# Rounding of the projection and value weights to their high parts shared between GpSimd and ScalarE

A Trainium2 kernel in raw Bass, reviewed for correctness before it was run.

## The reference

~~~python
import jax
import jax.numpy as jnp
from jax import lax
import numpy as np
D_MODEL = 1024
BATCH = 1
SEQ = 1024
DEPTH = 2
GRID_W = 64
CTX_LEN = 256
HEAD_DIM = 64
ATT_WIDTH = D_MODEL // 2
ATT_HEADS = ATT_WIDTH // HEAD_DIM
LRU_WIDTH = D_MODEL // 2
LRU_BLOCKS = 8
LRU_BLOCK = LRU_WIDTH // LRU_BLOCKS
LRU_CONV = 4
LRU_PAD = (2, 1)
LRU_C = 8.0
IN_WIDTH_EVEN = 3 * ATT_WIDTH + 2 * LRU_WIDTH
WIN_ROWS_MAX = 8
WIN_COLS = 16
Q_ROWS = 2
SC_WIDTH = D_MODEL
SC_CONV = 3
SC_PAD = (1, 1)
FFN_HIDDEN = ((8 * D_MODEL + 3 * 256 - 1) // (3 * 256)) * 256
N_EVEN = (DEPTH + 1) // 2
N_ODD = DEPTH // 2
EPS = 1e-6
kernel_name = "hybrid_na_rglru_shortconv_dit"
def rmsnorm(x, g):
    xf = x.astype(jnp.float32)
    y = xf * lax.rsqrt(jnp.mean(xf * xf, axis=-1, keepdims=True) + EPS)
    return (y * g.astype(jnp.float32)).astype(x.dtype)
def adaln(cond, w, b):
    m = jax.nn.silu(cond) @ w + b
    return jnp.split(m[..., None, :], 6, axis=-1)
def modulate(x, shift, scale):
    return x * (1 + scale) + shift
def dwconv(x, w, pad):
    ch = x.shape[-1]
    return lax.conv_general_dilated(x, w[:, None, :].astype(x.dtype), window_strides=(1,),
                                    padding=[pad], dimension_numbers=("NWC", "WIO", "NWC"),
                                    feature_group_count=ch)
def swiglu(h, w_gu, w_down):
    gt, up = jnp.split(h @ w_gu, 2, axis=-1)
    return (jax.nn.silu(gt) * up) @ w_down
def linear_scan(a, b, h0, reverse):
    if reverse:
        b = b.at[:, -1].add(a[:, -1] * h0)
    else:
        b = b.at[:, 0].add(a[:, 0] * h0)
    def combine(l, r):
        return l[0] * r[0], r[0] * l[1] + r[1]
    _, h = lax.associative_scan(combine, (a, b), reverse=reverse, axis=1)
    return h
def rglru_coeffs(xc, w_r, b_r, w_i, b_i, lam):
    bsz, s, _ = xc.shape
    xb = xc.reshape(bsz, s, LRU_BLOCKS, LRU_BLOCK)
    f32 = jnp.float32
    r = jax.nn.sigmoid(jnp.einsum("bsgi,gij->bsgj", xb, w_r.astype(f32)).reshape(bsz, s, LRU_WIDTH) + b_r.astype(f32))
    i = jax.nn.sigmoid(jnp.einsum("bsgi,gij->bsgj", xb, w_i.astype(f32)).reshape(bsz, s, LRU_WIDTH) + b_i.astype(f32))
    log_a = -LRU_C * r * jax.nn.softplus(-lam.astype(f32))
    return jnp.exp(log_a), jnp.sqrt(-jnp.expm1(2.0 * log_a)) * (i * xc)
def bidir_rglru(xl, xc, w_r, b_r, w_i, b_i, lam, ctx_out):
    xl32 = xl.astype(jnp.float32)
    xc32 = xc.astype(jnp.float32)
    lat, con = [], []
    for d, rev in enumerate((False, True)):
        a_c, u_c = rglru_coeffs(xc32, w_r[d], b_r[d], w_i[d], b_i[d], lam[d])
        h_c = linear_scan(a_c, u_c, jnp.zeros_like(xc32[:, 0]), rev)
        h0 = h_c[:, 0] if rev else h_c[:, -1]
        a_l, u_l = rglru_coeffs(xl32, w_r[d], b_r[d], w_i[d], b_i[d], lam[d])
        lat.append(linear_scan(a_l, u_l, h0, rev))
        con.append(h_c)
    yl = (lat[0] + lat[1]).astype(xl.dtype)
    yc = (con[0] + con[1]).astype(xc.dtype) if ctx_out else None
    return yl, yc
def neighbourhood_attention(q, k, v, k_ctx, v_ctx, rpb):
    bsz, s, nh, dh = q.shape
    rows = s // GRID_W
    wr = min(WIN_ROWS_MAX, rows)
    qg = (q * (dh ** -0.5)).reshape(bsz, rows, GRID_W, nh, dh)
    kg = k.reshape(bsz, rows, GRID_W, nh, dh)
    vg = v.reshape(bsz, rows, GRID_W, nh, dh)
    row_start = jnp.clip(jnp.arange(rows) - wr // 2, 0, rows - wr)
    row_idx = row_start[:, None] + jnp.arange(wr)
    col_start = jnp.clip(jnp.arange(GRID_W) - WIN_COLS // 2, 0, GRID_W - WIN_COLS)
    col_idx = col_start[:, None] + jnp.arange(WIN_COLS)
    dc = col_idx - jnp.arange(GRID_W)[:, None] + (WIN_COLS - 1)
    n_keys_win = wr * WIN_COLS
    def block(i):
        r0 = i * Q_ROWS
        qb = lax.dynamic_slice_in_dim(qg, r0, Q_ROWS, axis=1)
        ridx = lax.dynamic_slice_in_dim(row_idx, r0, Q_ROWS, axis=0)
        kw = jnp.take(jnp.take(kg, ridx, axis=1), col_idx, axis=3)
        vw = jnp.take(jnp.take(vg, ridx, axis=1), col_idx, axis=3)
        dr = ridx - (r0 + jnp.arange(Q_ROWS))[:, None] + (WIN_ROWS_MAX - 1)
        bias = rpb[:, dr[:, None, :, None], dc[None, :, None, :]]
        s_win = jnp.einsum("bqjhd,bqrjchd->bhqjrc", qb, kw) + bias[None]
        s_ctx = jnp.einsum("bqjhd,bnhd->bhqjn", qb, k_ctx)
        logits = jnp.concatenate([s_win.reshape(s_win.shape[:4] + (n_keys_win,)), s_ctx], axis=-1)
        p = jax.nn.softmax(logits.astype(jnp.float32), axis=-1).astype(v.dtype)
        p_win = p[..., :n_keys_win].reshape(s_win.shape)
        p_ctx = p[..., n_keys_win:]
        return (jnp.einsum("bhqjrc,bqrjchd->bqjhd", p_win, vw)
                + jnp.einsum("bhqjn,bnhd->bqjhd", p_ctx, v_ctx))
    out = lax.map(block, jnp.arange(rows // Q_ROWS))
    return jnp.moveaxis(out, 0, 1).reshape(bsz, s, nh * dh)
def context_attention(q, k, v):
    s = jnp.einsum("bnhd,bmhd->bhnm", q, k) * (q.shape[-1] ** -0.5)
    p = jax.nn.softmax(s.astype(jnp.float32), axis=-1).astype(v.dtype)
    out = jnp.einsum("bhnm,bmhd->bnhd", p, v)
    return out.reshape(out.shape[0], out.shape[1], -1)
def hybrid_mixer(hl, hc, w_in, w_out, conv_w, conv_b, lru_wr, lru_br, lru_wi, lru_bi, lru_lam, rpb, ctx_out):
    splits = [ATT_WIDTH, 2 * ATT_WIDTH, 3 * ATT_WIDTH, 3 * ATT_WIDTH + LRU_WIDTH]
    def heads(t):
        return t.reshape(t.shape[0], t.shape[1], ATT_HEADS, HEAD_DIM)
    q, k, v, xr, gr = jnp.split(hl @ w_in, splits, axis=-1)
    w_q, w_k, w_v, w_x, w_g = jnp.split(w_in, splits, axis=1)
    kc, vc = heads(hc @ w_k), heads(hc @ w_v)
    att = neighbourhood_attention(heads(q), heads(k), heads(v), kc, vc, rpb)
    xr = dwconv(xr, conv_w, LRU_PAD) + conv_b
    xc = dwconv(hc @ w_x, conv_w, LRU_PAD) + conv_b
    rec, rec_c = bidir_rglru(xr, xc, lru_wr, lru_br, lru_wi, lru_bi, lru_lam, ctx_out)
    y = jnp.concatenate([att, rec * jax.nn.gelu(gr)], axis=-1) @ w_out
    if not ctx_out:
        return y, None
    att_c = context_attention(heads(hc @ w_q), kc, vc)
    yc = jnp.concatenate([att_c, rec_c * jax.nn.gelu(hc @ w_g)], axis=-1) @ w_out
    return y, yc
def short_conv_mixer(h, w_in, w_conv, w_out):
    bg, cg, xv = jnp.split(h @ w_in, 3, axis=-1)
    return (bg * dwconv(cg * xv, w_conv, SC_PAD)) @ w_out
def setup_inputs(seed: int = 0) -> dict:
    key = jax.random.key(seed)
    ks = iter(jax.random.split(key, 32))
    D = D_MODEL
    f32 = jnp.float32
    def nrm(shape, s):
        return s * jax.random.normal(next(ks), shape, f32)
    u = jax.random.uniform(next(ks), (N_EVEN, 2, LRU_WIDTH), f32, minval=0.9, maxval=0.999)
    p = u ** (1.0 / LRU_C)
    lam = jnp.log(p) - jnp.log1p(-p)
    return {
        "x": nrm((BATCH, SEQ, D), 1.0),
        "c": nrm((BATCH, D), 1.0),
        "ctx": nrm((BATCH, CTX_LEN, D), 1.0),
        "c_ctx": nrm((D,), 1.0),
        "mod_w": nrm((DEPTH, D, 6 * D), D ** -0.5),
        "mod_b": nrm((DEPTH, 6 * D), 0.02),
        "norm1_g": 1.0 + nrm((DEPTH, D), 0.05),
        "norm2_g": 1.0 + nrm((DEPTH, D), 0.05),
        "ffn_w_gu": nrm((DEPTH, D, 2 * FFN_HIDDEN), D ** -0.5),
        "ffn_w_down": nrm((DEPTH, FFN_HIDDEN, D), FFN_HIDDEN ** -0.5),
        "e_w_in": nrm((N_EVEN, D, IN_WIDTH_EVEN), D ** -0.5),
        "e_w_out": nrm((N_EVEN, ATT_WIDTH + LRU_WIDTH, D), (ATT_WIDTH + LRU_WIDTH) ** -0.5),
        "e_conv_w": nrm((N_EVEN, LRU_CONV, LRU_WIDTH), LRU_CONV ** -0.5),
        "e_conv_b": nrm((N_EVEN, LRU_WIDTH), 0.02),
        "e_lru_wr": nrm((N_EVEN, 2, LRU_BLOCKS, LRU_BLOCK, LRU_BLOCK), LRU_BLOCK ** -0.5),
        "e_lru_br": nrm((N_EVEN, 2, LRU_WIDTH), 0.02),
        "e_lru_wi": nrm((N_EVEN, 2, LRU_BLOCKS, LRU_BLOCK, LRU_BLOCK), LRU_BLOCK ** -0.5),
        "e_lru_bi": nrm((N_EVEN, 2, LRU_WIDTH), 0.02),
        "e_lru_lam": lam,
        "e_rpb": nrm((N_EVEN, ATT_HEADS, 2 * WIN_ROWS_MAX - 1, 2 * WIN_COLS - 1), 0.1),
        "o_w_in": nrm((N_ODD, D, 3 * SC_WIDTH), D ** -0.5),
        "o_conv_w": nrm((N_ODD, SC_CONV, SC_WIDTH), SC_CONV ** -0.5),
        "o_w_out": nrm((N_ODD, SC_WIDTH, D), SC_WIDTH ** -0.5),
        "final_g": 1.0 + nrm((D,), 0.05),
    }
def reference(x, c, ctx, c_ctx, mod_w, mod_b, norm1_g, norm2_g, ffn_w_gu, ffn_w_down,
              e_w_in, e_w_out, e_conv_w, e_conv_b, e_lru_wr, e_lru_br, e_lru_wi, e_lru_bi,
              e_lru_lam, e_rpb, o_w_in, o_conv_w, o_w_out, final_g):
    h, hc = x, ctx
    for l in range(DEPTH):
        even = l % 2 == 0
        ctx_out = any(j % 2 == 0 for j in range(l + 1, DEPTH))
        sh1, sc1, g1, sh2, sc2, g2 = adaln(c, mod_w[l], mod_b[l])
        n_lat = modulate(rmsnorm(h, norm1_g[l]), sh1, sc1)
        if even or ctx_out:
            csh1, csc1, cg1, csh2, csc2, cg2 = adaln(c_ctx, mod_w[l], mod_b[l])
            n_ctx = modulate(rmsnorm(hc, norm1_g[l]), csh1, csc1)
        if even:
            e = l // 2
            y, yc = hybrid_mixer(n_lat, n_ctx, e_w_in[e], e_w_out[e], e_conv_w[e], e_conv_b[e],
                                 e_lru_wr[e], e_lru_br[e], e_lru_wi[e], e_lru_bi[e], e_lru_lam[e],
                                 e_rpb[e], ctx_out)
        else:
            o = l // 2
            y = short_conv_mixer(n_lat, o_w_in[o], o_conv_w[o], o_w_out[o])
            yc = short_conv_mixer(n_ctx, o_w_in[o], o_conv_w[o], o_w_out[o]) if ctx_out else None
        h = h + g1 * y
        h = h + g2 * swiglu(modulate(rmsnorm(h, norm2_g[l]), sh2, sc2), ffn_w_gu[l], ffn_w_down[l])
        if ctx_out:
            hc = hc + cg1 * yc
            hc = hc + cg2 * swiglu(modulate(rmsnorm(hc, norm2_g[l]), csh2, csc2), ffn_w_gu[l], ffn_w_down[l])
    return rmsnorm(h, final_g)
_drawn_inputs = setup_inputs
def setup_inputs(seed=0):
    import zlib
    import numpy as np
    out = dict(_drawn_inputs(seed))
    spreads = {}
    factors = {'norm2_g': 2.744, 'e_lru_br': 8.0, 'e_lru_bi': 8.0, 'e_rpb': 8.0}
    for name, (base, spread) in spreads.items():
        noise = np.random.default_rng([zlib.crc32(name.encode()), seed]).standard_normal(out[name].shape)
        drawn = base * np.exp(spread * noise) if base else spread * noise
        out[name] = jnp.asarray(drawn.astype(out[name].dtype))
    for name, factor in factors.items():
        out[name] = (out[name] * factor).astype(out[name].dtype)
    return out
~~~

## The kernel before

This version passed the check below.

Parts that the change does not touch are left out, as marked.

~~~python
from contextlib import ExitStack
import concourse.bass as bass
from concourse import mybir
ALU = mybir.AluOpType
ACT = mybir.ActivationFunctionType
AX_X = mybir.AxisListType.X
F32 = mybir.dt.float32
F32R = mybir.dt.float32r
P = 128
EPS = 1e-6
FAR = 1e30
GRID = 64
HALF = 512
UNIT = 1024
class Steps:
    def __init__(self, eng, sem):
        self.eng, self.sem, self.n, self.base = eng, sem, 0, 0
    def run(self, ins):
        ins.then_inc(self.sem, 1)
        self.n += 1
        self.eng.wait_ge(self.sem, self.base + self.n)
    def begin_loop(self, i, per):
# ... lines 23 to 26 left out
def backbone(nc, t):
    x, context, out = t["x"], t["ctx"], t["out"]
    _, SEQ, D = x.shape
    CTX = context.shape[1]
    FT = D // P
    TT = SEQ // P
    CT = CTX // P
    KEYS = CTX + SEQ
    LT = t["e_conv_b"].shape[1] // P
    HID = t["ffn_w_down"].shape[1]
    ROUNDS = HID // (2 * P)
    _, HEADS, NR, NC = t["e_rpb"].shape
    MODS = 6
# ... lines 40 to 42 left out
    with es:
        def sem(name):
            return es.enter_context(nc.semaphore(name))
        def keep(name, shape, dt=F32):
            return es.enter_context(nc.sbuf_tensor(name, shape, dt))
        def at(kb, name, shape, dt=F32):
            with ExitStack() as s:
                if kb:
                    s.enter_context(nc.sbuf_tensor("below_" + name, [P, int(kb * 256)], F32))
                return s.enter_context(nc.sbuf_tensor(name, shape, dt))
        h_spill = nc.dram_tensor("h_spill", (P, FT, SEQ), F32, kind="Internal").ap()
        q_spill = nc.dram_tensor("q_spill", (2, LT, P, SEQ), F32, kind="Internal").ap()
        k_spill = nc.dram_tensor("k_spill", (2, LT, P, KEYS), F32, kind="Internal").ap()
        v_spill = nc.dram_tensor("v_spill", (KEYS, LT * P), F32, kind="Internal").ap()
        r_spill = nc.dram_tensor("r_spill", (LT, P, SEQ), F32, kind="Internal").ap()
        z_spill = nc.dram_tensor("z_spill", (HID // P, P, SEQ), F32, kind="Internal").ap()
        COLS = 8
        ROWS = SEQ // GRID
        KINDS = ((0, 2 * COLS), (GRID - 2 * COLS, 2 * COLS), (None, 3 * COLS))
        KIND_AT = (0, 2 * P, 4 * P)
        KIND_ALL = 7 * P
        PITCH = 9
        FIRST_TILE = (3, 0, 6)
        rpb_cols = nc.dram_tensor("rpb_cols", (COLS, PITCH, HEADS, NR * COLS), F32, kind="Internal").ap()
        rpb_full = nc.dram_tensor("rpb_full", (HEADS, P, PITCH * P), F32, kind="Internal").ap()
# ... lines 68 to 163 left out
        WIDE = 24 * ROWS + CTX
# ... lines 165 to 175 left out
        bank = es.enter_context(nc.psum_tensor("bank", [P, 8, HALF], F32))
        bank_f = bank[:, :, :].rearrange("p b n -> p (b n)")
        def w_slot(s):
            return w_hi4[:, s, :], w_lo4[:, s, :]
        def out_slot(j):
            return (o_hi[0][:], o_lo0[:]) if j == 0 else (o_hi[1][:], w_lo4[:, 1, :]) if j == 1 else w_slot((0, 1, 3, 2)[j % 4])
        U_P = 0
        U_V = U_P + 4 * LT
        U_O = U_V + 4
# ... lines 185 to 187 left out
        THEN = ("_then_qk_hi_stored0", "_then_qk_hi_stored1", "_then_qk_lo_stored0", "_then_qk_lo_stored1", "_then_qk_lo_stored2",
# ... lines 189 to 245 left out
        NORMS = ([(h_in, 0, HALF, 0, mods, SH1), (h_in, 1, HALF, 0, mods, SH1), (ctx_t, 0, CTX, 1, mods_ctx, SH1)]
# ... lines 247 to 250 left out
        FIN_GROUP = (4, 5, 2, 4, 5, 4, 5, 4)
        FIN_BANK = (6, 6, 0, 6, 2, 0, 6, 4)
# ... lines 253 to 255 left out
        SPREAD = (0, 1, 5) + (6,) * 8
        PAR = dict(n1=0, n2=16, nf=32, conv_w=40, conv_b=56, br=60, bi=68, lam=76, short_w=84, c=108)
# ... lines 258 to 267 left out
        V_TILES = TT + CT
        V_ORDER = list(range(TT, V_TILES)) + list(range(TT))
        STEPS = TT * HEADS
        BLOCKS = STEPS // 4
# ... lines 272 to 283 left out
        PARTS = ((0, 2), (2, 4), (4, 7))
# ... lines 285 to 295 left out
        GROUPS = ((0, 0), (1, 0), (0, 1), (1, 1), (0, 2), (2, 0), (2, 1), (2, 2), (3, 0), (3, 1))
        PIECES = (1, 3, 5, 6, 7)
        GATE_CHUNKS = ((0, CTX, 2), (CTX, HALF, CTX + 5), (CTX + HALF, HALF, CTX + 5 + HALF))
        def used_p(i, j):
            return s_proj, 10 * i + (5, 4, 8, 10)[j]
        def used_o(j):
            return s_out, j + 1
        EARLY = 4
        FIRST = ((0, 0), (0, 1), (3, 0), (0, 2), (3, 1), (0, 3), (3, 2), (3, 3))
        REST = (1, 2, 4, 5, 6)
        LEAD = ((1, 0), (2, 0), (1, 1), (4, 0), (6, 0), (5, 0))
        MAKE = ((1, 0), (2, 0), (4, 0), (5, 0), (1, 1), (6, 0), (5, 1), (2, 1), (6, 1), (4, 1))
        TOKENS = (1, 2, 4, 6, 5)
        MOVED = {(4, 0): 3, (1, 1): 4, (5, 1): 0, (6, 1): 3}
        F0, S, F1 = range(3)
        PAIRS = (HID // P, 3 * FT // 2, HID // P)
        ROUND = (HID // (2 * P), FT // 2, HID // (2 * P))
        PAIR0 = (0, PAIRS[F0], PAIRS[F0] + PAIRS[S])
        OUT = (2 * FT, 2 * FT + 16 * (ROUND[F0] - 1), 2 * FT + 16 * (ROUND[F0] + ROUND[S] - 2))
        NORM = (N_F0, N_S, N_F1)
        LAST_OUT = (0, OUT[F0] + 16 * (ROUND[F0] - 2), OUT[S] + 16 * (ROUND[S] - 2))
        X_BANK = (0, 3, 4, 5)
        BANKS = ({1: 2, 2: 1, 4: 6, 6: 0, 5: 1}, {1: 7, 2: 6, 4: 2, 5: 0, 6: 1}, {1: 7, 2: 1, 4: 6, 5: 2, 6: 1})
        DOWN_BANK = (0, 3, 4, 5)
# ... lines 320 to 349 left out
        BESIDE = 6
        def slot(st, n, p):
            if p >= BESIDE and n == 5:
                return slot_5[:, 0, :], slot_5[:, 1, :]
# ... lines 354 to 380 left out
        HI, LO = 0, 1
        ACTS = {
# ... lines 383 to 390 left out
        LOW_F = {1: [low_f[:, k, two] for k in range(4)], 2: [low_f[:, 4 + k, two] for k in range(4)],
                 4: [x_rms[:, k, one] for k in range(4)], 5: [x_rms[:, 4 + k, one] for k in range(4)],
                 6: [a22_f[:, 2 + k // 2, k % 2 * HALF:(k % 2 + 1) * HALF] for k in range(4)]}
        SETS = ("abcabcabcab", "acba", "abcabcabcab")
# ... lines 395 to 432 left out
        MACC = 2 + LT * FT
        MOD_AT = ([(0, i) for i in (9, 11, 13, 15)] + [(r, i) for r in range(1, 9) for i in (2, 5, 8, 11, 14)] + [(9, i) for i in (1, 2, 3, 4)])
# ... lines 435 to 442 left out
        def _(sp):
            w_in, w_out = t["e_w_in"][0], t["e_w_out"][0]
            AW = LT * P
            def load_unit(u, parity, src):
                if u >= 2:
                    sp.wait_ge(s_split, u - 1)
                dst = raw[:, parity, :]
                if len(src.shape) == 3:
                    dst = dst.rearrange("p (k m) -> p k m", k=src.shape[1])
                sp.dma_start(dst, src).then_inc(s_raw[parity], 16)
            def column_unit(w, col):
                return w[:, bass.ds(col, P)].rearrange("(k p) m -> p k m", p=P)
# ... lines 455 to 543 left out
            for j in range(4):
                load_unit(U_V + j, j % 2, wv[:, 2 * j:2 * j + 2, 2 * AW:3 * AW])
                if j == 1:
                    for k in range(4, FT):
# ... lines 548 to 615 left out
            def load_pair(st, p, b):
# ... lines 617 to 620 left out
                else:
                    sp.wait_ge(s_wlo, 7 * PAIR0[st])
                sp.dma_start(pair_raw[:, b, :].rearrange("p (k m) -> p k m", m=P), column_unit(weights_in(st), pair_units(st, p)[b])).then_inc(s_raw[b], 16)
            def store_z(st, p, j):
                kind, tile = pair_kind(st, p)
# ... lines 626 to 681 left out
            def load_round(st, r, which=None):
                src = weights_down(st)
                for j, c, h in pieces(st, r):
                    if which is not None and which not in (h, "h" if j == 0 else "w"):
                        continue
                    k = 2 * r + c
                    if j == 0:
                        stored_z(st, k)
                    from_ = (z_spill[k] if j == 0 else src[k * P:(k + 1) * P, :])
                    if h is not None:
                        from_ = from_[:, h * HALF:(h + 1) * HALF]
                    elif j and set_of(st, r) == "b":
                        from_ = from_.rearrange("p (a c) -> p a c", a=2)
                    sp.dma_start(down_operand(st, r, j, c, h)[2], from_).then_inc(s_down[set_of(st, r) + ("" if h is None else str(h))], 16)
            def down_loads(st):
                last = PAIRS[st] - 1
# ... lines 698 to 740 left out
                        load_mod_f(v)
            for st in (F0, S, F1):
                products_loads(st)
                down_loads(st)
                if st == F1:
                    sp.wait_ge(s_out, OUT[F1] + 16 * (ROUND[F1] - 2))
                    sp.dma_start(gain_row[:], bass.AP(tensor=t["final_g"].tensor, offset=0, ap=[[0, P], [1, D]])).then_inc(s_grow, 16)
            for tt in range(TT):
                sp.wait_ge(s_fin, tt + 1)
                sp.dma_start(out[0, tt * P:(tt + 1) * P, :], fin_rows[tt % 4][:]).then_inc(s_store[tt % 4], 16)
            for j in range(4):
                sp.wait_ge(s_store[j], 16 * TT // 4)
        @block.gpsimd
        def _(pool):
            steps = Steps(pool, s_bstep)
            steps.run(nc.gpsimd.memset(ident[:], 0.0))
            nc.gpsimd.affine_select(out=ident[:], in_=ident[:], compare_op=ALU.not_equal, fill=1.0, base=0,
                                    pattern=[[-1, P]], channel_multiplier=1).then_inc(s_ident, 1)
            nc.gpsimd.memset(zero[:], 0.0)
            nc.gpsimd.memset(eps_t[:], EPS).then_inc(s_ident, 1)
            nc.gpsimd.memset(ones[:], 1.0).then_inc(s_ident, 1)
            pool.wait_ge(s_rpb, 16)
            steps.run(nc.gpsimd.memset(rpb_src[:], FAR))
            for to, lo, n in ((0, 0, 23), (24, 8, 23), (55, 7, 16)):
                nc.gpsimd.tensor_scalar(rpb_src[:, to:to + n], rpb_neg[:, lo:lo + n], -1.0, None, ALU.mult).then_inc(s_neg, 1)
            pool.sem_inc(s_rfree, 1)
            pool.wait_ge(s_ident, 3)
            def split(u, slot, parity, free=None):
                w_hi, w_lo = w_slot(slot)
                pool.wait_ge(s_raw[parity], 8 * u + (16 - 8 * parity))
                if free is not None:
                    pool.wait_ge(*free)
                nc.gpsimd.tensor_tensor(w_hi, raw[:, parity, :], ones[:, 0:1].to_broadcast([P, UNIT]),
                                        ALU.mult).then_inc(s_hi, 1)
                pool.wait_ge(s_hi, u + 1)
                nc.gpsimd.tensor_tensor(w_lo, raw[:, parity, :], w_hi, ALU.subtract).then_inc(s_split, 1)
            def store_lru(i):
                pool.wait_ge(s_lru, i + 2)
                nc.gpsimd.dma_start(r_spill[i], lru_q[:, 0, 0:SEQ]).then_inc(s_rst, 16)
                pool.wait_ge(s_rst, 16 * (i + 1))
                pool.sem_inc(s_rfree, 1)
            for j in range(4):
                split(j, j, j % 2)
            pool.wait_ge(s_spill, 16)
            pool.wait_ge(s_norm, 8 * (N_CTX + 1))
            nc.gpsimd.memset(gate_w[:], 0.0).then_inc(s_gwz, 1)
            nc.gpsimd.memset(far_rows[:], FAR).then_inc(s_far, 1)
            for lo, w in ((0, 2), (CTX + 2, 3), (KEYS + 5, 1)):
                nc.gpsimd.memset(x_pad[:, lo:lo + w], 0.0).then_inc(s_pad, 1)
            def split_piece(i, x):
                n, g = 5 * i + x, PIECES[x]
                w = CTX if GROUPS[g][1] == 2 else HALF
                pool.wait_ge(s_projev, 10 * i + 5 + g + 1)
                pool.wait_ge(s_qkh, n + 1)
                nc.gpsimd.tensor_tensor(qk_raw[:, n % 3, 0:w].bitcast(F32R), qk_raw[:, n % 3, 0:w], qk_hi[:, n % 2, 0:w], ALU.subtract).then_inc(s_qkl, 1)
            for i in range(LT):
                split_piece(i, 0)
                split_piece(i, 1)
                if i + 1 < LT:
                    split(4 * i + 4, 0, 0, used_p(i, 0))
                    split(4 * i + 5, 1, 1, used_p(i, 1))
                else:
                    for j in range(2):
                        split(U_V + j, j, j, used_p(i, j))
                for x in (2, 3, 4):
                    split_piece(i, x)
                if i >= 1:
                    store_lru(i - 1)
                for j in (2, 3):
                    split(4 * i + 4 + j if i + 1 < LT else U_V + j, j, j % 2, used_p(i, j))
            store_lru(LT - 1)
            def preset_bias():
                pool.wait_ge(s_v, CT)
                for j, (_, w) in enumerate(KINDS):
                    at_ = KIND_AT[j] + CTX * j + ROWS * w
                    nc.gpsimd.memset(bias_t[:, :, at_:at_ + CTX], 0.0).then_inc(s_preset, 1)
            def split_values(pair):
                for hh in range(2):
                    split_head_values(pair, hh)
            def split_head_values(pair, hh):
                slot = pair % 2
                pool.wait_ge(s_vraw, 16 * (pair + 1))
                if pair >= 2:
                    pool.wait_ge(s_pv, 4 * (pair - 1))
                own, other = (slice(64 * a, 64 * a + 64) for a in (hh, 1 - hh))
                one = ones[:, 0:64].rearrange("p (a c) -> p a c", a=1).to_broadcast([P, V_TILES, 64])
                steps.run(nc.gpsimd.tensor_tensor(v_st[hh][:, slot, :, own], v_raw[:, :, own], one, ALU.mult))
                nc.gpsimd.tensor_tensor(v_st[hh][:, slot, :, other], v_raw[:, :, own], v_st[hh][:, slot, :, own], ALU.subtract).then_inc(s_vp, 1)
                pool.wait_ge(s_vp, 2 * pair + hh + 1)
            def y_ready(g):
                pool.wait_ge(s_fold, g + 1)
                pool.wait_ge(s_invr, g + 1)
                y, rows = block_of(g, y_f), rows_of(g)[0]
                one_row = ones[rows, 0:32].rearrange("p (a c) -> p a c", a=1).to_broadcast([64, ROWS, 32])
                nc.gpsimd.tensor_tensor(y, y, inv_rows[g % 2][rows, :].rearrange("p (r c) -> p r c", c=32), ALU.mult).then_inc(s_yf, 1)
                pool.wait_ge(s_yf, g + 1)
                nc.gpsimd.tensor_tensor(block_of(g, act_hi), y, one_row, ALU.mult).then_inc(s_yh, 1)
                pool.wait_ge(s_yh, g + 1)
                nc.gpsimd.tensor_tensor(block_of(g, act_lo), y, block_of(g, act_hi), ALU.subtract).then_inc(s_yl, 1)
                pool.wait_ge(s_yl, g + 1)
            def lru_low(j):
                pool.wait_ge(s_ylh, j + 1)
                nc.gpsimd.tensor_tensor(act_lo[:, LT + j, :], r_f[:, j, :], act_hi[:, LT + j, :], ALU.subtract).then_inc(s_yll, 1)
                pool.wait_ge(s_yll, j + 1)
            def out_weight(j):
                w_hi, w_lo = out_slot(j)
                pool.wait_ge(s_raw[j % 2], 8 * (U_O + j) + (16 - 8 * (j % 2)))
                if j < 6:
                    pool.wait_ge(*((s_pv, 3 * BLOCKS // 4), (s_min, STEPS - TT), (s_v, V_TILES), (s_pv, BLOCKS - 1),
                                   (s_pv, BLOCKS - 1), used_o(1))[j])
                else:
                    pool.wait_ge(*used_o(j - 4))
                nc.gpsimd.tensor_tensor(w_hi, raw[:, j % 2, :], ones[:, 0:1].to_broadcast([P, UNIT]),
                                        ALU.mult).then_inc(s_hi, 1)
                pool.wait_ge(s_hi, U_O + j + 1)
                nc.gpsimd.tensor_tensor(w_lo, raw[:, j % 2, :], w_hi, ALU.subtract).then_inc(s_split, 1)
                pool.wait_ge(s_split, U_O + j + 1)
            preset_bias()
# ... lines 859 to 870 left out
            def operand_low(st, n, p):
                at_, (high, low) = operand_at(st, n, p), slot(st, n, p)
                if p < EARLY and n in (0, 3):
                    from_ = slot_full(slot_at(n, p))
# ... lines 875 to 878 left out
                pool.wait_ge(s_whi, at_ + 1)
                nc.gpsimd.tensor_tensor(low, from_, high, ALU.subtract).then_inc(s_wlo, 1)
            def first_half_low(st, f):
                pool.wait_ge(s_nhi, 8 * NORM[st] + f + 1)
                hi, lo = ACTS[0 if f < 4 else 3][f % 4]
                nc.gpsimd.tensor_tensor(lo, x_rms[:, f, one], hi, ALU.subtract).then_inc(s_n0, 1)
            def down_low(st, r):
                for i, piece in enumerate(pieces(st, r)):
                    hi, lo, full = down_operand(st, r, *piece)
                    pool.wait_ge(s_h2, pieces_before(st, r) + i + 1)
                    nc.gpsimd.tensor_tensor(lo, full, hi, ALU.subtract).then_inc(s_l2, 1)
            def first_lows(st):
                for e in range(7):
# ... lines 892 to 908 left out
        def _(pe):
            def product(dst, w, x_hi, x_lo, first, last):
                w_hi, w_lo = w
                pe.matmul(dst, w_hi, x_hi, start=first, stop=False)
                pe.matmul(dst, w_lo, x_hi, start=False, stop=False)
                return pe.matmul(dst, w_hi, x_lo, start=False, stop=last)
            def columns(dst, slot, a_hi, a_lo, sl, norm=None, at_k=None):
                w_hi, w_lo = w_slot(slot)
                for k in range(FT):
                    if at_k is not None and k in at_k:
                        at_k[k]()
                    if norm is not None:
                        pe.wait_ge(s_norm, 8 * norm + k + 1)
                    w = (w_hi[:, k * P:(k + 1) * P], w_lo[:, k * P:(k + 1) * P])
                    mm = product(dst, w, a_hi[:, k, sl], a_lo[:, k, sl], k == 0, k == FT - 1)
                return mm
            def norm_sum(n):
                pe.wait_ge(s_sum, 8 * (n - N_F0 + 1))
                for j in range(NORMS[n][2] // P):
                    mm = pe.matmul(bank[:, 7, j:j + 1], sumsq[:, j * P:(j + 1) * P], ones[:, 0:1], start=True, stop=True)
                mm.then_inc(s_ss, 1)
            def norm_spread(n):
                pe.wait_ge(s_rstd, n - N_F0 + 2)
                for j in range(NORMS[n][2] // P):
                    mm = pe.matmul(bank[:, SPREAD[n], j * P:(j + 1) * P], ones[:, :], diag[:, j, :], start=True, stop=True)
                mm.then_inc(s_bc, 1)
            def mod_totals(n, acc):
                pe.wait_ge(*((s_macc, 8 * n + 10) if n < LT else (s_macc, MACC + FT * (n - LT + 1))))
                b = 7 if n < LT else 6
                for m in range(FT):
                    mm = pe.matmul(bank[:, b, m:m + 1], acc[:, m * P:(m + 1) * P], ones[:, 0:1], start=True, stop=True)
                mm.then_inc(s_mfin, 1)
            def out_groups(n0, group, norm):
                turn, banks = 2, (4, 5)
                for idx in range(16):
# ... lines 944 to 946 left out
                    group(half, m, bank[:, banks[idx % turn], :]).then_inc(s_out, 1)
                    if norm is not None and idx == 8:
                        norm_sum(norm)
                    if norm is not None and idx == 9:
                        norm_spread(norm)
            def fin_turn(tt, fs=range(FT)):
# ... lines 953 to 976 left out
            def x_spread(n):
                for j in range(NORMS[n][2] // P):
                    mm = pe.matmul(bank[:, SPREAD[n], j * P:(j + 1) * P], ones[:, :], x_diag[:, 4 * n + j, :], start=True, stop=True)
                mm.then_inc(s_bc, 1)
            def mod_turn(c):
# ... lines 982 to 1046 left out
            for n, tt in enumerate(V_ORDER):
# ... lines 1048 to 1050 left out
                for k in range(FT):
                    if n == 0 and k % 2 == 0:
                        pe.wait_ge(s_split, U_V + k // 2 + 1)
                    w_hi, w_lo = w_slot(k // 2)
                    sl = slice((k % 2) * HALF, (k % 2 + 1) * HALF)
                    mm = product(bank[:, n % 4, :], (a_hi[:, k, c0:c0 + P], a_lo[:, k, c0:c0 + P]),
                                 w_hi[:, sl], w_lo[:, sl], k == 0, k == FT - 1)
                mm.then_inc(s_v, 1)
                if n == V_TILES - 3:
# ... lines 1060 to 1173 left out
            def pair_products(st, p):
# ... lines 1175 to 1214 left out
                part(6)
            def down_group(st, rounds, idx, b, free):
                half, m = divmod(idx, FT)
                if free is not None:
                    pe.wait_ge(*free)
                sl = slice(half * HALF, (half + 1) * HALF)
                for r in rounds:
# ... lines 1222 to 1259 left out
            def fin_products(both, last):
                held = {4: 6, 5: 7, 2: None}
                for m in range(FT):
                    b = FIN_GROUP[m]
                    free = made(PAIR0[F1] + PAIRS[F1] - 1, C12) if held[b] is None else (s_hup, OUT[F1] + 16 * last + held[b] + 3)
                    held[b] = FT + m
                    if m == 6:
                        fin_early(3)
                        fin_late((4, 5), range(4))
                    if m == 7:
                        fin_late((4, 5), (4,))
                    down_group(F1, both, FT + m, b, free)
                    if m == 0:
                        fin_early(0)
# ... lines 1274 to 1289 left out
        def _(act):
            def square(n, f, ready=None):
                src, half, w, *_ = NORMS[n]
                if ready is not None:
                    act.wait_ge(*ready)
                if n > N_F0 or f >= 2:
# ... lines 1296 to 1313 left out
            def token_high(st, n, k):
                if n == 6:
                    act.wait_ge(s_nhi, 8 * (NORM[st] + 1) + 2 * k + 2)
                else:
                    act.wait_ge(s_fs, summed(st, n, k))
                nc.scalar.copy(ACTS[n][k][HI], LOW_F[n][k]).then_inc(s_hs, 1)
            def operand_high(st, n, p):
                g, s = PAIR0[st] + p, slot_at(n, p)
# ... lines 1322 to 1326 left out
                else:
                    act.wait_ge(s_prod, slot_done(st, n, p))
                    if n in (0, 3):
                        act.wait_ge(s_raw[0], 8 * U_F0 + 16 * (g + 1))
                    elif n == 5:
                        act.wait_ge(s_raw[1], 8 * U_F0 + 16 * (g + 1))
                    else:
                        act.wait_ge(s_tsum, 4 * g + summed_w(n, p))
                    if n in (1, 2):
                        from_ = t_sum[:, n - 1, :]
                    else:
                        from_ = pair_raw[:, 1 if n == 4 else 0, 0:HALF] if n in (0, 4) else pair_raw[:, 1 if n == 5 else 0, HALF:]
                nc.scalar.copy(slot(st, n, p)[0], from_).then_inc(s_whi, 1)
            def first_product_copied(st, p):
                g = PAIR0[st] + p
# ... lines 1342 to 1344 left out
                if st == S and p < EARLY:
                    act.wait_ge(s_macc, MACC + MODS * FT)
                nc.scalar.copy(p1_at(p), bank[:, x_bank(p), :]).then_inc(s_p1, 1)
            def silu_first(st, p):
                g = PAIR0[st] + p
# ... lines 1350 to 1368 left out
            def down_high(st, r, lo=0, hi=None):
                of = set_of(st, r)
                for j, c, h in pieces(st, r)[lo:hi]:
                    act.wait_ge(s_down[of if h is None else of + str(h)], 64 * (uses_before(st, r) + 1))
                    high, _, full = down_operand(st, r, j, c, h)
                    nc.scalar.copy(high, full).then_inc(s_h2, 1)
            def joint(st):
                n, n0 = NORM[st], LAST_OUT[st]
# ... lines 1377 to 1428 left out
            def pair_work(st, p):
                ahead = p + 1 if p + 1 < PAIRS[st] else None
                todo = () if ahead is None else operands(st, ahead)
                if p >= EARLY:
                    first_product_copied(st, p)
                for n in range(7):
# ... lines 1435 to 1440 left out
                    if n in todo:
                        operand_high(st, n, ahead)
                    if ahead is None and n in (3, 6):
                        down_high(st, 0, 4 * (n == 6), 4 + 4 * (n == 6))
            def down_work(st):
# ... lines 1446 to 1497 left out
            for c in range(2):
                act.wait_ge(s_modmm, FT * (c + 1))
                for a in range(2 - c):
                    nc.scalar.copy(mod_row[:, c, a * HALF:(a + 1) * HALF], bank[0:2, 4 + 2 * c + a, :]).then_inc(s_modrow, 1)
            act.wait_ge(s_xp, TT)
            act.dma_start(h_spill, h_in[:, :, :]).then_inc(s_spill, 16)
            act.wait_ge(s_const, 2)
            for n in (0, 1, 2):
                src, _, w, gain, shift, which = NORMS[n]
                for f in range(FT):
# ... lines 1508 to 1514 left out
                        if k >= 3:
                            act.wait_ge(s_norm, k - 2)
                        nc.scalar.activation(scaled[:, k % 3, 0:w], x_rms[:, f, cols(n)], ACT.Identity, bias=shift[:, which, f:f + 1],
                                             scale=gains[:, gain, f:f + 1]).then_inc(s_xma, 1)
                        act.wait_ge(s_xma, k // 2 + 1)
                    else:
                        act.wait_ge(s_xm, k // 2 + 1)
                    nc.scalar.copy(act_hi[:, f, cols(n)], scaled[:, k % 3, 0:w]).then_inc(s_nhi, 1)
            act.wait_ge(s_norm, 8 * (N_CTX + 1))
            for i in range(LT):
                def out_of(g):
                    act.wait_ge(s_proj, 10 * i + g + 1)
                def store_piece(i, x, a):
                    n, (unit, part) = 5 * i + x, GROUPS[PIECES[x]]
                    w = CTX if part == 2 else HALF
                    if a:
                        act.wait_ge(s_qkl, n + 1)
                        tile, done = qk_raw[:, n % 3, 0:w], s_ql[n % 3]
                    else:
                        act.wait_ge(s_qkh, n + 1)
                        tile, done = qk_hi[:, n % 2, 0:w].bitcast(F32), s_qh[n % 2]
                    if part < 2:
                        dst = q_spill[a, i] if unit == 1 else k_spill[a, i, :, CTX:]
                        act.dma_start(dst.rearrange("p (j h n) -> h p j n", j=TT, h=2)[part],
                                      tile.rearrange("p (j n) -> p j n", j=TT)).then_inc(done, 16)
                    else:
                        act.dma_start(k_spill[a, i, :, 0:CTX], tile).then_inc(done, 16)
                act.wait_ge(s_conv, i + 1)
                for g, (unit, part) in enumerate(GROUPS[:8]):
                    out_of(g)
                    w = CTX if part == 2 else HALF
                    if unit == 0:
                        dst = 2 if part == 2 else CTX + 5 + part * HALF
                        nc.scalar.copy(x_pad[:, dst:dst + w], bank[:, g % 5, 0:w]).then_inc(s_projev, 1)
                        continue
                    piece = PIECES.index(g)
                    n = 5 * i + piece
                    if n >= 2:
                        act.wait_ge(s_qh[n % 2], X_DONE + 16 * (n // 2))
                        act.wait_ge(s_qkl, n - 1)
                    if n >= 3:
                        act.wait_ge(s_ql[n % 3], X_DONE + 16 * (n // 3))
                    if part < 2:
                        scale = -(64 ** -0.5) if unit == 1 else 1.0
                        nc.scalar.activation(by_blocks(qk_hi[:, n % 2, :]), by_rows(bank[:, g % 5, :]), ACT.Copy, scale=scale).then_inc(s_qkh, 1)
                        nc.scalar.activation(by_blocks(qk_raw[:, n % 3, :]), by_rows(bank[:, g % 5, :]), ACT.Copy, scale=scale).then_inc(s_projev, 1)
                    else:
                        nc.scalar.copy(qk_hi[:, n % 2, 0:w], bank[:, g % 5, 0:w]).then_inc(s_qkh, 1)
                        nc.scalar.copy(qk_raw[:, n % 3, 0:w], bank[:, g % 5, 0:w]).then_inc(s_projev, 1)
                    store_piece(i, piece, 0)
                    if piece >= 2:
                        store_piece(i, piece - 2, 1)
                if i == 0:
                    act.wait_ge(s_spill, 16)
                act.wait_ge(s_gw, i * 128 + 128)
                nc.scalar.copy(gate_hi[:], gate_w[:]).then_inc(s_gwh, 1)
                act.wait_ge(s_conv, i + 2)
                nc.scalar.copy(xc_hi[:], x_conv[:]).then_inc(s_xch, 1)
                act.wait_ge(s_lru, i + 1)
                for g in (8, 9):
                    out_of(g)
                    nc.scalar.activation(g_gelu[:, (g - 8) * HALF:(g - 7) * HALF], bank[:, g % 5, :],
                                         ACT.Gelu_apprx_tanh).then_inc(s_projev, 1)
                    store_piece(i, g - 5, 1)
                if i == 0:
                    act.wait_ge(s_const, 3)
                for g in range(12):
                    m, (lo, w, _) = g // 3, GATE_CHUNKS[g % 3]
                    of = i + (m % 2 * 8 + m // 2 * LT)
                    act.wait_ge(s_gate, 12 * i + g + 1)
                    nc.scalar.activation((lru_i if m % 2 else lru_r)[:, m // 2, lo:lo + w], bank[:, 5 + g % 3, 0:w], ACT.Tanh,
                                         bias=half_b[:, of:of + 1], scale=0.5).then_inc(s_gatev, 1)
                act.wait_ge(s_gatev, 12 * i + 15)
                act.wait_ge(s_rfree, i + 1)
                for d in range(2):
                    sp = sp2[:, i + d * LT:i + d * LT + 1]
                    nc.scalar.activation(lru_q[:, d, :], lru_r[:, d, :], ACT.Tanh, bias=sp, scale=sp).then_inc(s_s, 1)
                for d in range(2):
                    sp = sp4[:, i + d * LT:i + d * LT + 1]
                    nc.scalar.activation(lru_r[:, d, :], lru_r[:, d, :], ACT.Exp, bias=sp, scale=sp).then_inc(s_s, 1)
                act.wait_ge(s_s, 4 * i + 4)
                for d in range(2):
                    nc.scalar.activation(lru_q[:, d, :], lru_q[:, d, :], ACT.Sqrt).then_inc(s_rs, 1)
            for j in range(2):
                act.wait_ge(s_qh[j], X_DONE + 16 * (5 * LT // 2))
            for j in range(3):
                act.wait_ge(s_ql[j], X_DONE + 16 * ((5 * LT + 2 - j) // 3))
            for n, tt in enumerate(V_ORDER):
                act.wait_ge(s_v, n + 1)
                at_ = (n + 1) % 5
                if n >= 5:
                    act.wait_ge(s_vst[at_], 32 * (n // 5))
                nc.scalar.copy(v_tok[:, at_, :], bank[:, n % 4, :]).then_inc(s_vev, 1)
                act.wait_ge(s_vev, n + 1)
                for a in range(2):
# ... lines 1610 to 1619 left out
            def turned_high(s):
# ... lines 1621 to 1630 left out
                o = (2 + 2 * (s % 2)) * HALF
                nc.scalar.copy(pt_hi[g % 2][:, i, 0:n, :], bank_f[:, o:o + n * P].rearrange("p (c n) -> p c n", n=P)).then_inc(s_pth, 1)
            def inverse_rows(g):
                rows = rows_of(g)[0]
                act.wait_ge(s_spread, g + 1)
                if g >= 2:
                    act.wait_ge(s_yf, g - 1)
                nc.scalar.copy(inv_rows[g % 2][rows, :].rearrange("p (r j c) -> p j r c", j=4, c=COLS),
                               bank[rows, 7, :].rearrange("p (j r c) -> p j r c", j=4, c=COLS)).then_inc(s_invr, 1)
            def low_part_moved(g):
                act.wait_ge(s_pv, g + 1)
                nc.scalar.copy(block_tiles(g, y_f), bank[rows_of(g + 2)[0], 6, :].rearrange("p (j r c) -> p j r c", j=4, c=COLS)).then_inc(s_moved, 1)
            def lru_high(j):
                if j == 0:
                    act.wait_ge(s_rin, 16 * LT)
                if j == 2:
                    act.wait_ge(s_vp, HEADS)
                nc.scalar.copy(act_hi[:, LT + j, :], r_f[:, j, :]).then_inc(s_ylh, 1)
            for j in range(-2, STEPS + 8):
                if j + 2 < STEPS:
# ... lines 1651 to 1677 left out
        def _(dve):
            steps = Steps(dve, s_dve)
            V = nc.vector
# ... lines 1681 to 1712 left out
            def mod_unit(u):
                n, k = divmod(u, FT)
                acc, from_, scalar = bank_f[:, HALF:HALF + UNIT], mod_in_f[:, u % 4, :], cond[:, k, 0:1]
                dve.wait_ge(s_mp[u % 4], 16 * (2 * LT + u // 4 + 1))
                if k == 0:
# ... lines 1718 to 1733 left out
            def weight_sum(st, n, p):
                g = PAIR0[st] + p
                ra, rb = pair_raw[:, 0, :], pair_raw[:, 1, :]
                if n == 1:
                    if p == 1:
                        dve.wait_ge(s_k0, 16 + 32 * (st + 1))
                    else:
                        for b in range(2):
                            dve.wait_ge(s_raw[b], 8 * U_F0 + 16 * (g + 1))
                    if p:
                        dve.wait_ge(s_wlo, operand_at(st, 1, p - 1) + 1)
                    a, b = (slot_46_f[:, 0, :], slot_46_f[:, 1, :]) if p == 1 else (ra[:, one], rb[:, one])
                    ins = V.tensor_tensor(t_sum[:, 0, :], b, a, ALU.subtract)
                elif n == 2:
                    if p == 1:
                        dve.wait_ge(s_raw[1], 8 * U_F0 + 16 * (g + 1))
                    if p:
                        dve.wait_ge(s_wlo, operand_at(st, 2, p - 1) + 1)
# ... lines 1752 to 1756 left out
                else:
                    if p == 1:
                        dve.wait_ge(s_raw[0], 8 * U_F0 + 16 * (g + 1))
                    if p >= EARLY:
                        dve.wait_ge(s_wlo, operand_at(st, 3, p) + 1)
# ... lines 1762 to 1993 left out
            dve.wait_ge(s_modmm, 2 * FT)
            V.tensor_copy(mod_row[:, 1, HALF:UNIT], bank[0:2, 7, :]).then_inc(s_modrow_d, 1)
            mod_first(1)
            dve.wait_ge(s_modset, 2 * 2)
# ... lines 1998 to 2069 left out
            def recur(i):
# ... lines 2071 to 2077 left out
                for d in range(2):
                    R, I, Q = lru_r[:, d, :], lru_i[:, d, :], lru_q[:, d, :]
# ... lines 2080 to 2167 left out
INPUTS = ("x", "c", "ctx", "c_ctx", "mod_w", "mod_b", "norm1_g", "norm2_g", "ffn_w_gu", "ffn_w_down", "e_w_in",
          "e_w_out", "e_conv_w", "e_conv_b", "e_lru_wr", "e_lru_br", "e_lru_wi", "e_lru_bi", "e_lru_lam", "e_rpb",
          "o_w_in", "o_conv_w", "o_w_out", "final_g")
def kernel(**inputs):
# ... lines 2172 to 2176 left out
    for name in INPUTS:
        a = np.ascontiguousarray(inputs[name])
        arrays["in_" + name] = a
        tensors[name] = nc.dram_tensor("in_" + name, a.shape, F32, kind="ExternalInput").ap()
    tensors["out"] = nc.dram_tensor("out", inputs["x"].shape, F32, kind="ExternalOutput").ap()
# ... lines 2182 to 2185 left out
~~~

## The change

Each weight unit is split into a rounded high part and a remainder for the three-product matmul. GpSimd did both steps for every unit. This version keeps both steps there for the first four units. For the other sixteen units of the projection and value stages ScalarE makes the high part with a copy, and GpSimd only subtracts. The ScalarE copies sit where the old weights of the slot are already consumed, to take load off GpSimd.

~~~diff
--- before.py
+++ after.py
@@ -764,15 +764,14 @@
             for to, lo, n in ((0, 0, 23), (24, 8, 23), (55, 7, 16)):
                 nc.gpsimd.tensor_scalar(rpb_src[:, to:to + n], rpb_neg[:, lo:lo + n], -1.0, None, ALU.mult).then_inc(s_neg, 1)
             pool.sem_inc(s_rfree, 1)
             pool.wait_ge(s_ident, 3)
-            def split(u, slot, parity, free=None):
+            def split(u, slot, parity):
                 w_hi, w_lo = w_slot(slot)
-                pool.wait_ge(s_raw[parity], 8 * u + (16 - 8 * parity))
-                if free is not None:
-                    pool.wait_ge(*free)
-                nc.gpsimd.tensor_tensor(w_hi, raw[:, parity, :], ones[:, 0:1].to_broadcast([P, UNIT]),
-                                        ALU.mult).then_inc(s_hi, 1)
+                if u < 4:
+                    pool.wait_ge(s_raw[parity], 8 * u + (16 - 8 * parity))
+                    nc.gpsimd.tensor_tensor(w_hi, raw[:, parity, :], ones[:, 0:1].to_broadcast([P, UNIT]),
+                                            ALU.mult).then_inc(s_hi, 1)
                 pool.wait_ge(s_hi, u + 1)
                 nc.gpsimd.tensor_tensor(w_lo, raw[:, parity, :], w_hi, ALU.subtract).then_inc(s_split, 1)
             def store_lru(i):
                 pool.wait_ge(s_lru, i + 2)
@@ -796,19 +795,19 @@
             for i in range(LT):
                 split_piece(i, 0)
                 split_piece(i, 1)
                 if i + 1 < LT:
-                    split(4 * i + 4, 0, 0, used_p(i, 0))
-                    split(4 * i + 5, 1, 1, used_p(i, 1))
+                    split(4 * i + 4, 0, 0)
+                    split(4 * i + 5, 1, 1)
                 else:
                     for j in range(2):
-                        split(U_V + j, j, j, used_p(i, j))
+                        split(U_V + j, j, j)
                 for x in (2, 3, 4):
                     split_piece(i, x)
                 if i >= 1:
                     store_lru(i - 1)
                 for j in (2, 3):
-                    split(4 * i + 4 + j if i + 1 < LT else U_V + j, j, j % 2, used_p(i, j))
+                    split(4 * i + 4 + j if i + 1 < LT else U_V + j, j, j % 2)
             store_lru(LT - 1)
             def preset_bias():
                 pool.wait_ge(s_v, CT)
                 for j, (_, w) in enumerate(KINDS):
@@ -1538,15 +1537,23 @@
                         act.dma_start(dst.rearrange("p (j h n) -> h p j n", j=TT, h=2)[part],
                                       tile.rearrange("p (j n) -> p j n", j=TT)).then_inc(done, 16)
                     else:
                         act.dma_start(k_spill[a, i, :, 0:CTX], tile).then_inc(done, 16)
+                def weight_high(j):
+                    u = 4 * i + 4 + j if i + 1 < LT else U_V + j
+                    act.wait_ge(s_raw[j % 2], 8 * u + (16 - 8 * (j % 2)))
+                    act.wait_ge(*used_p(i, j))
+                    nc.scalar.copy(w_slot(j)[0], raw[:, j % 2, :]).then_inc(s_hi, 1)
                 act.wait_ge(s_conv, i + 1)
                 for g, (unit, part) in enumerate(GROUPS[:8]):
                     out_of(g)
                     w = CTX if part == 2 else HALF
                     if unit == 0:
                         dst = 2 if part == 2 else CTX + 5 + part * HALF
                         nc.scalar.copy(x_pad[:, dst:dst + w], bank[:, g % 5, 0:w]).then_inc(s_projev, 1)
+                        if part == 2:
+                            weight_high(0)
+                            weight_high(1)
                         continue
                     piece = PIECES.index(g)
                     n = 5 * i + piece
                     if n >= 2:
@@ -1569,14 +1576,16 @@
                 act.wait_ge(s_gw, i * 128 + 128)
                 nc.scalar.copy(gate_hi[:], gate_w[:]).then_inc(s_gwh, 1)
                 act.wait_ge(s_conv, i + 2)
                 nc.scalar.copy(xc_hi[:], x_conv[:]).then_inc(s_xch, 1)
+                weight_high(2)
                 act.wait_ge(s_lru, i + 1)
                 for g in (8, 9):
                     out_of(g)
                     nc.scalar.activation(g_gelu[:, (g - 8) * HALF:(g - 7) * HALF], bank[:, g % 5, :],
                                          ACT.Gelu_apprx_tanh).then_inc(s_projev, 1)
                     store_piece(i, g - 5, 1)
+                weight_high(3)
                 if i == 0:
                     act.wait_ge(s_const, 3)
                 for g in range(12):
                     m, (lo, w, _) = g // 3, GATE_CHUNKS[g % 3]
~~~

## The check

The check is the build for the chip, then a run in the instruction-level simulator with its race detector on. The run must end, and the outputs must be finite and agree with the reference within bounds. The ways it can end:

A. it passes
B. a data race: two accesses to the same memory (SBUF, PSUM or DRAM) that nothing orders, a PSUM bank conflict among them
C. a semaphore race: a wait that different increments can meet, or an increment or clear that is not ordered with a wait and can change what the wait sees
D. deadlock or hang: instructions wait on each other for ever, whether the build finds the cycle, the simulator stops, or the run times out
E. NaN or inf turns up in an output or on the way
F. wrong values: finite, but they differ from the reference by more than the check allows
G. a read of memory that was never written or still holds another tile's data, or an access out of bounds
H. the build refuses the kernel: no space, an operand or instruction that the hardware rules do not allow, or a check of the builder such as low-precision accumulation
I. the chip stops the program with an error

## The review, before the run

**Counts on `s_hi`.**
- With `LT` = 4, `U_V` = 16 and `U_O` = 20.
- GpSimd gives 4 increments (`if u < 4`).
- ScalarE gives four per trip, because `unit == 0 and part == 2` holds only at g = 4. That is 16, for a total of 20.
- In `weight_high`, u runs 4, 5, … 19 in order. GpSimd consumes in the same order with `pool.wait_ge(s_hi, u + 1)`.
- `out_weight(j)` still waits for `U_O + j + 1` = 21 onward. Its own increments start only after GpSimd has seen 20.

**`raw` reuse.**
- ScalarE waits `8 * u + (16 - 8 * (j % 2))`. For u = 4 that is 48, the third even load; for u = 5 it is 48, the third odd load.
- `load_unit` refills a parity only after `s_split >= u - 1`. That increment follows the GpSimd subtract, which follows the ScalarE copy through `s_hi`. Both readers therefore finish before the next DMA.
- GpSimd no longer waits on `s_raw` for these units. The DMA → ScalarE → GpSimd order covers it.

**Weight slots.**
- Unit 0 is used by groups 0, 2, 4; unit 1 by 1, 3; unit 2 by 5–7; unit 3 by 8, 9.
- `used_p` gives 5, 4, 8, 10, which matches, so `w_hi` is not overwritten under a matmul.
- `w_lo` inherits the same order through `s_hi`. PE reads the new pair only after `s_split`.
- The earlier GpSimd read of `w_hi` in the slot is ordered through `s_split`, PE and `s_proj`.

**Blocking of ScalarE.** ScalarE now waits for weight loads in its own queue.
- `weight_high(0)` and `weight_high(1)` follow `out_of(4)`, so their `s_proj` waits are already met. Units 4i+4 and 4i+5 need `s_split` 4i+3 and 4i+4. For i >= 1 those are splits of the previous trip, whose high parts ScalarE made then; for i = 0 they are among the first four units, where GpSimd does both steps.
- `weight_high(2)` needs the load of 4i+6, hence `s_split` 4i+5. GpSimd reaches that after `split_piece(i, 0)`, `split_piece(i, 1)` and the earlier copy. `store_lru(i - 1)` comes later and is not needed.
- `weight_high(3)` needs `s_split` 4i+6 and `s_proj` 10i+10, which `out_of(9)` has already seen.
- Groups 6 and 7 need `s_qkl` 5i+2 and 5i+3. The latter is piece 2, behind two splits whose high copies were issued earlier.

**Place of least trust: the SP queue between the unit loads.**
- It is mostly left out. The visible tail places loads for `range(4, FT)` after `U_V + 1`, before `U_V + 2`.
- If they wait on VectorE work that itself needs this trip's gates, `weight_high(2)` would close a cycle.
- By that point x_pad is complete, and `gate_hi` and `xc_hi` are issued. VectorE can then do the convolution, both low parts and the previous recurrence.
- Only work placed behind this trip's gate activations could block, and nothing shown puts it there.

**Second doubt: the hand-over of `s_hi`.**
- GpSimd's wait for 4 must not be met by ScalarE's first increment, for u = 4.
- That copy is ordered after `s_split` 3, which covers unit 2 but not unit 3. Unit 5 is ordered after `s_split` 4.
- The missing step closes if SP waits for `s_gwz`, raised after `split(3)`, before loading unit 4. Loading the first gate weights there is natural but not visible.

**Numerics and build.**
- `nc.scalar.copy` into high tiles is already used for `act_hi` and the later weight operands, and the subtract absorbs any rounding difference. The Trainium skill's "ScalarE: Activation LUTs" says copy appears in every table set, so no wrong table can apply.
- Shapes are [128, 1024] on both sides, including the value units viewed flat.
- No PSUM access and no new memory is involved.

Chances: A 72%, B 4%, C 8%, D 11%, E 0.5%, F 2%, G 1%, H 1%, I 0.5%.

Forecast: A.

## The result

The version failed with a semaphore race.

~~~text
SemaphoreRace: Activation (I-15189) increments semaphore 145:unit_hi from 4 to 5 and is not ordered after Pool (I-1341)'s wait for it >= 4, which can be met by Pool (I-1339) (incremented it to 4) and also by this update: on hardware the wait may pass after either.
~~~

## The repair

A later version passed the same check. Against the failing version:

~~~diff
--- before.py
+++ after.py
@@ -1536,18 +1536,20 @@
                         dst = q_spill[a, i] if unit == 1 else k_spill[a, i, :, CTX:]
                         act.dma_start(dst.rearrange("p (j h n) -> h p j n", j=TT, h=2)[part],
                                       tile.rearrange("p (j n) -> p j n", j=TT)).then_inc(done, 16)
                     else:
                         act.dma_start(k_spill[a, i, :, 0:CTX], tile).then_inc(done, 16)
                 def weight_high(j):
                     u = 4 * i + 4 + j if i + 1 < LT else U_V + j
                     act.wait_ge(s_raw[j % 2], 8 * u + (16 - 8 * (j % 2)))
                     act.wait_ge(*used_p(i, j))
+                    if u == 4:
+                        act.wait_ge(s_split, 4)
                     nc.scalar.copy(w_slot(j)[0], raw[:, j % 2, :]).then_inc(s_hi, 1)
                 act.wait_ge(s_conv, i + 1)
                 for g, (unit, part) in enumerate(GROUPS[:8]):
                     out_of(g)
                     w = CTX if part == 2 else HALF
                     if unit == 0:
                         dst = 2 if part == 2 else CTX + 5 + part * HALF
                         nc.scalar.copy(x_pad[:, dst:dst + w], bank[:, g % 5, 0:w]).then_inc(s_projev, 1)
                         if part == 2:
~~~

## Why

**The fault.** Two engines now increment one counting semaphore, and at the hand-over nothing orders the second engine after the first engine's wait. The tool calls the semaphore `unit_hi`. The lines that create `s_hi` are not printed, but the counts match it.

Before the change, every increment of `s_hi` in the printed code came from GpSimd, in `split` and `out_weight`. Each was followed on the same engine by its own wait, `pool.wait_ge(s_hi, u + 1)`, so no later increment could stand in for the one awaited.

**The arithmetic.**
- `for j in range(4): split(j, j, j % 2)` takes the `u < 4` branch. GpSimd increments `s_hi` to 1, 2, 3 and 4, waiting for each value in turn. The increment to 4 and the wait for 4 both belong to unit 3.
- ScalarE's first increment is in trip i = 0, at g = 4, in `weight_high(0)`, so u = 4. It is the update "from 4 to 5" in the message.
- Suppose it came while the count stood at 3. The count would become 4, and GpSimd's wait for unit 3 would pass on ScalarE's increment. The simulated run took the harmless order; the checker objects that nothing enforces it.

**What stood before ScalarE's increment.**
- `act.wait_ge(s_raw[j % 2], 8 * u + (16 - 8 * (j % 2)))` asks for 48 on parity 0, the load of unit 4. `load_unit` gates that load with `sp.wait_ge(s_split, u - 1)`, which is 3. Three splits mean units 0, 1 and 2, not unit 3.
- `act.wait_ge(*used_p(i, j))` asks for `s_proj` 5. Groups 0 to 4 multiply with units 0 and 1 only.
- `s_qkl`, raised by GpSimd after `split(3)`, would have given the order. ScalarE first waits for it when n reaches 2, at group 5, which comes after this call.
- Any path through lines left out is ruled out by the message itself, which says "is not ordered after".

**The repair.** The lines that cure it are `if u == 4:` and `act.wait_ge(s_split, 4)`. `s_split` reaches 4 only when the subtract of unit 3 completes, and that subtract stands behind GpSimd's wait for `s_hi` 4. ScalarE can no longer add to the count before that wait has passed. This removes the ambiguity and does not merely hide it, and the repaired version passed the same check. The diff contains nothing else.

**Why u = 4 is enough.**
- ScalarE makes the increments from 5 to 20 alone and in program order, so GpSimd's waits for 5 to 20 each depend on one ordered producer.
- At the way back, `out_weight(0)` increments to 21 on GpSimd, after GpSimd's own wait for 20.
- The repair adds no cycle: `split(3)` needs the load of unit 3, for which `load_unit` waits for `s_split` 2, and nothing printed there depends on `weight_high`; the repaired version ran to its end.

A separate semaphore for ScalarE's high parts would also remove the shared count (not run).

**Not settled.** The evidence does not show how close in time the two increments come. Nor does it show whether the order had any margin beyond the waits listed above.

## On a chip

The wait for unit 3 could in principle pass early on a chip, since the code orders nothing there, but ScalarE reaches its increment only after the norm and projection waits, so the bad order looks unlikely. If it happened, the subtract for slot 3 could start before its high part was known to be complete; later waits would still be right, because both increments count. Whether it would read stale data is not settled: the Trainium skill's "GPSIMD Engine Reference" gives each core its own 16 partitions and reports stale reads only for partitions that a different core wrote.

## The review in hindsight

The review found the cause and chose another letter. Under "Second doubt: the hand-over of `s_hi`" it stated that GpSimd's wait for 4 must not be met by ScalarE's first increment, and that ScalarE's copy "is ordered after `s_split` 3, which covers unit 2 but not unit 3". That is the tool's message.

The step that went wrong is "The missing step closes if SP waits for `s_gwz`". A wait that was not visible was taken as likely because loading gate weights there "is natural", and C was given 8%. The lines around the first gate load are left out, so the guess could not be checked; the fault was in weighing it above a gap counted out in the open.

The printed code supported the gap further. Groups 0 to 4 use only units 0 and 1, so `used_p` adds nothing. A visible signal that would have helped, `s_qkl`, is first awaited by ScalarE at group 5, after `weight_high(0)`. The change moved a producer to another engine and added no wait for the old producer's last unit.

The rest of the review's counts, on `raw`, the slots and the 20 increments, agree with the repaired version passing.

## What to carry to other kernels

When part of a producer's work moves to another engine but keeps the old counting semaphore, look at the hand-over: the new engine's first increment must not be able to stand in for one of the old engine's, and ordering it after the last wait that the old engine's own increments are meant to meet is enough. Compute the waits in front of that first increment with real numbers; a buffer-recycling wait such as `s_split >= u - 1` at u = 4 can fall exactly one unit short. A total that balances does not show this, because a counting wait cannot tell whose increment it saw. One wait at the hand-over was enough here.
